# Two-layer trunk with sparse attention, gated convolution, third branch and output projection

A Trainium2 kernel in Tile, and a series of changes to it. Each change is traced through the code, then its result is given.

Each layer projects normalized activations through chunks of weight units: a unit is loaded by DMA, split into a high and a low F32R part, and multiplied in three products into a PSUM accumulator. Generators for indexing, attention, convolution norm and matrix mixtures are kept in `stages`, and transposes in `turns`; `background` advances both between units. In `combine`, the remaining projections and the three branch products alternate with `strassen` generators, which compute gate blocks from seven half-size block products held in two `mm` tiles and one lent accumulator. Most gate blocks go through DRAM tiles in `gates` and are loaded back by `paced`. Slots of each tag and the tracked dependences between tiles order the engines, with `issue_after` and priorities shaping the schedule.

## The inputs

The reference program's inputs, by name, type and shape:

~~~text
x: float32 [1, 256, 2048]
norm_w: float32 [2, 2048]
w_in: float32 [2, 2048, 18064]
conv_w: float32 [2, 31, 1, 1024]
conv_b: float32 [2, 1024]
conv_ln_w: float32 [2, 1024]
conv_ln_b: float32 [2, 1024]
w_a_out: float32 [2, 1024, 2048]
w_b_out: float32 [2, 1024, 2048]
w_c_out: float32 [2, 1024, 2048]
w_out: float32 [2, 2048, 2048]
final_norm_w: float32 [2048]
~~~

## The kernel

This version passes the check below. Parts that the changes do not touch are left out, as marked.

~~~python
from contextlib import ExitStack, nullcontext
from functools import partial
import concourse.bass as bass
import concourse.tile as tile
from concourse import mybir
from concourse._compat import with_exitstack
F32 = mybir.dt.float32
F32R = mybir.dt.float32r
U16 = mybir.dt.uint16
AF = mybir.ActivationFunctionType
ALU = mybir.AluOpType
AX = mybir.AxisListType
P = 128
S = 256
NT = S // P
D = 2048
KD = D // P
CW = 1024
KC = CW // P
DEPTH = 2
NH = 8
NIH = 16
TOPK = 64
TAPS = 31
PRE = 2
URGENT = 10 ** 6
EPS = 1e-6
NEG = -1e30
TAKEN = -3e38
RATES = (2.35, 2.35, 2.35, 2.35)
TURN = (8, 8)
EARLY = (4, 6)
LATE = (6, 6)
MERGED = ((3, 7), (3, 6), (3, 5))
FAST = ((2, 0), (2, 1), (0, 0), (0, 1))
SCALE = float(128 ** -0.5)
WI_SCALE = float(16 ** -0.5 * 128 ** -0.5)
O_QA, O_KA, O_VA, O_ZA = 0, 1024, 1280, 1536
O_QI, O_KI, O_WI = 2560, 4608, 4736
O_UA, O_UG, O_ZB = 4752, 5776, 6800
O_QC, O_KC, O_VC, O_ZC, O_G = 7824, 8848, 9872, 10896, 11920
P_CW, P_CB, P_LW, P_LB, P_END = 0, 248, 256, 264, 272
C_NW, C_X, C_ID, C_ONE, C_CB, C_SM, C_UP, C_COS, C_SIN, C_PR = (
    0, 32, 544, 672, 800, 1056, 1184, 1312, 1568, 1824)
C_END = C_PR + DEPTH * P_END
@with_exitstack
def trunk(ctx: ExitStack, tc: tile.TileContext, x, xt, w_in, w_a, w_b, w_c, w_out,
          fnw, consts, out):
    nc = tc.nc
    cp = ctx.enter_context(tc.tile_pool(name="consts", bufs=1))
    wp = ctx.enter_context(tc.tile_pool(name="weights", bufs=1))
    sp = ctx.enter_context(tc.tile_pool(name="slots", bufs=1))
    tp = ctx.enter_context(tc.tile_pool(name="temps", bufs=1))
    dp = ctx.enter_context(tc.tile_pool(name="scratch", bufs=1, space=bass.MemoryType.DRAM))
    ap = ctx.enter_context(tc.tile_pool(name="acc", bufs=1, space=bass.MemoryType.PSUM))
    mp = ctx.enter_context(tc.tile_pool(name="mm", bufs=2, space=bass.MemoryType.PSUM))
    cst = cp.tile([P, C_END], F32, name="cst")
    xin = x.rearrange("(t p) d -> p t d", p=P)
    first = [None]
    def queued():
        return tc.issue_after(first[0].ins) if first[0] is not None else nullcontext()
    idle = tp.tile([P, P], F32, tag="dg", bufs=1, name="idle")
    nc.vector.memset(idle, 0.0)
    eps = cp.tile([P, 1], F32, name="eps")
# ... lines 65 to 68 left out
    upper_r, ones_r = (cp.tile([P, P], F32R, name=n) for n in ("upper_r", "ones_r"))
    def heads(a, n):
        return a.unsqueeze(1).to_broadcast([a.shape[0], n, a.shape[-1]])
# ... lines 72 to 76 left out
    uid = [0]
    def nm(s):
        uid[0] += 1
        return f"{s}_{uid[0]}"
    def slot(dt=F32):
        return sp.tile([P, KC, S], dt, tag="s8", bufs=12, name=nm("s8"))
    def big():
        return [slot(), slot()]
    def at(b, k):
        return b[k // KC][:, k % KC, :]
    def parts(n, own=()):
        own = list(own)
        return own + [slot(F32R).rearrange("p (k w) t -> p k w t", w=2) for _ in range(n // 4 - len(own))]
    def part(b, i, k, n=1, ts=slice(0, S)):
        return b[k // 4][:, k % 4:k % 4 + n, i, ts]
    def hi(b, k, n=1, ts=slice(0, S)):
        return part(b, 0, k, n, ts)
    def lo(b, k, n=1, ts=slice(0, S)):
        return part(b, 1, k, n, ts)
    def split_at(b, k, n, src, ts=slice(0, S)):
        split(hi(b, k, n, ts), lo(b, k, n, ts), src)
    def mm_tile():
        return mp.tile([P, 1024], F32, tag="mm", name=nm("mm"))
    turn_of = [0]
    lent = [None]
    def acc_tile():
        turn_of[0] = 1 - turn_of[0] if lent[0] is None else 1 - lent[0]
        return ap.tile([P, 2, 512], F32, tag=("acc", "acd")[turn_of[0]], name=nm("acc"))
    def lend():
        lent[0] = 1 - turn_of[0]
        return ap.tile([P, 2, 512], F32, tag=("acc", "acd")[lent[0]], name=nm("acc"))[:, 0, :]
    def t4(dt=F32):
        return tp.tile([P, 1024], dt, tag="t4", bufs=8, name=nm("t4"))
    def ev():
        return tp.tile([P, 512], F32, tag="ev", bufs=3, name=nm("ev"))
    def small(w=16, bufs=8):
        return tp.tile([P, w], F32, tag=f"sm{w}", bufs=bufs, name=nm("sm"))
    waiting = []
    count = [0]
    stages = []
    def advance(e):
        try:
            e[1] = count[0] + next(e[0])
        except StopIteration:
            (stages if e in stages else turns).remove(e)
    turns = []
    def background(mm):
        for es in (turns, [e for e in stages if e[2]()][:wide[0]]):
            due = sorted((e for e in es if e[1] <= count[0]), key=lambda e: (e[3], e[1]))
            for e in due[:pace[0]]:
                with tc.issue_after(mm.ins), tc.issue_after(lows[0].ins), tc.issue_after(highs[0].ins):
                    advance(e)
    def settle():
        while turns:
            advance(turns[0])
    def words(slots):
        if slots:
            both = sp.tile([P, 4096], U16, tag="s8", bufs=12, name=nm("s8"))
            return both[:, :2048], both[:, 2048:]
        return tuple(tp.tile([P, 2048], U16, tag="t4", bufs=8, name=nm("t4")) for _ in range(2))
    def turn_in(src, dst, then=None, slots=True, turn=TURN, early=False):
        own, cols = words(slots)
        rows = own.rearrange("p (t w d) -> p t w d", t=NT, w=2)
        s16 = src.bitcast(U16).rearrange("p t (d w) -> p t d w", w=2)
        with tc.high_priority():
            for i in range(2):
                nc.scalar.copy(rows[:, :, i, :], s16[:, :, :, i])
        def steps():
# ... lines 145 to 163 left out
            if hasattr(more, "send"):
                yield from more
        entry = [steps(), count[0], lambda: True, 0]
        turns.append(entry)
        advance(entry)
        return entry
    def start(gen, ready=lambda: True, rank=0):
        stages.append([gen, 0, ready, rank])
        return stages[-1]
    def finish():
        while stages:
            advance(stages[0])
    every = [1]
    pace = [1]
    wide = [2]
    sums = []
    def add_taps():
        while sums:
            sums.pop(0)()
    def drain(after):
        with tc.issue_after(after.ins):
            add_taps()
        if waiting and waiting[0][0] <= 0 and count[0] % every[0] == 0:
            with tc.issue_after(highs[0].ins):
                for f in waiting.pop(0)[1]:
# ... lines 189 to 191 left out
    def flush():
        while waiting:
            for f in waiting.pop(0)[1]:
                f()
            add_taps()
        add_taps()
    newest = [None]
    landed = [None]
    lows = [None]
    highs = [None]
    def paced(dst, src, **kw):
        mark, copy = small(3, 12), small(5, 4)
        with tc.high_priority():
            nc.scalar.copy(mark, landed[0][:, 0, 0:3])
        seen = nc.gpsimd.tensor_copy(copy[:, :3], mark)
        with tc.issue_after(seen.ins):
            nc.gpsimd.dma_start(dst, src, **kw)
    def operands(shape):
        return tuple(wp.tile(shape, F32R, tag=t, bufs=3, name=nm(t)) for t in ("wh", "wl"))
    def load_unit(w, k0, kn, segs, dst=None):
        n = sum(c for _, c in segs)
        raw = wp.tile([P, kn, n], F32, tag="raw", bufs=6, name=nm("raw"))
        if dst is None:
            dst = operands([P, kn, n])
        count[0] += 1
        with tc.high_priority():
            o = 0
            for c0, c in segs:
                src = w[k0 * P:(k0 + kn) * P, c0:c0 + c].rearrange("(k p) c -> p k c", p=P)
                rows = slice(0, P)
                if count[0] == 2:
                    nc.scalar.dma_start(raw[:64, :, o:o + c], src[:64])
                    rows = slice(64, P)
                with queued():
                    dma = nc.sync.dma_start(raw[rows, :, o:o + c], src[rows])
                if count[0] <= 9:
                    first[0] = dma
                o += c
            if count[0] == 9:
                with queued():
                    first[0] = nc.sync.dma_start(cst[:, C_ID:], consts[:, C_ID:])
        return (raw, *dst)
    def high(u):
        with tc.high_priority():
            highs[0] = nc.scalar.copy(u[1], u[0])
        landed[0] = u[1].bitcast(F32)
    def low(u):
        with tc.high_priority():
            sub = nc.vector.tensor_sub(u[2], u[0], u[1].bitcast(F32))
        lows[0] = sub
        drain(sub)
    def unit(*args, **kw):
        u = load_unit(*args, **kw)
        high(u)
        low(u)
        return u[1:]
    def mult(o, lhsT, rhs, start, stop):
        newest[0] = nc.tensor.matmul(o, lhsT, rhs, start=start, stop=stop, skip_group_check=True)
        return newest[0]
    def chunk_T(w, c0, n, act, nk, t0=0):
        acc = acc_tile()
        nf = n // P
# ... lines 254 to 267 left out
        return acc[:, :nf, :2 * nt]
    def total(acc, dst):
        with tc.high_priority():
            nt = acc.shape[2] // 2
            nc.scalar.copy(dst, acc[:, :, nt:])
            nc.vector.tensor_add(dst, acc[:, :, :nt], dst)
    def summed(acc):
        nf = acc.shape[1]
        v = ev()[:, :nf * acc.shape[2] // 2]
        v3 = v.rearrange("p (f t) -> p f t", f=nf)
        total(acc, v3)
        return v, v3
    def chunk_first(act, units):
        acc = acc_tile()
        for k0 in range(0, KD, 2):
# ... lines 283 to 286 left out
            for m, (n, (k, w_)) in enumerate(order):
                if m == len(ks) and between:
                    between()
                i, j = ((0, 0), (1, 0), (0, 1))[n]
                for t in range(NT):
                    mm = mult(acc[:, t, :], part(act, i, k)[:, 0, t * P:(t + 1) * P], w_[j],
                              k == 0 and n == 0, k == KD - 1 and n == 2)
            background(mm)
        return acc
    def token_products(accs, n, w_, act, k0, ku, nk, ts):
        for i, j in ((0, 0), (1, 0), (0, 1)):
            for t, acc in zip(ts, accs):
                for k in range(ku):
                    a = part(act, i, k0 + k, 1, slice(t * P, (t + 1) * P))[:, 0, :]
                    mm = mult(acc[:, :n], a, w_[j][:, k, :], k0 + k == 0 and i == 0 and j == 0,
                              k0 + k == nk - 1 and j == 1)
        return mm
    def chunk_steps(w, segs, act, nk, ku=2, whole=False):
        acc = acc_tile()
        n = sum(c for _, c in segs)
        accs = [acc[:, t, :] for t in range(NT)]
        for k0 in range(0, nk, ku):
            background(token_products(accs, n, unit(w, k0, ku, segs), act, k0, ku, nk, range(NT)))
            yield k0 + ku == nk
        return acc if whole else accs
    def chunk_W(w, c0, act):
        acc = acc_tile()
        for k0 in range(0, KD, 2):
            background(token_products([acc[:, t, :] for t in range(NT)], 512, unit(w, k0, 2, [(c0, 512)]), act, k0, 2, KD,
                                      range(NT)))
        return acc
    def chunk_N(*args, **kw):
        steps = chunk_steps(*args, **kw)
        while True:
            try:
                next(steps)
            except StopIteration as e:
                return e.value
    def rsqrt_mean(ssum, n, buf=None):
        w_ = ssum.shape[-1]
        if buf is None:
            buf = small(8)[:, :4 * w_]
        if not isinstance(buf, tuple):
            buf = tuple(buf[:, i * w_:(i + 1) * w_] for i in range(4))
        r, m, a, b = buf
        with tc.high_priority(offset=URGENT):
            nc.scalar.activation(r, ssum, AF.Sqrt, scale=1.0 / n, bias=eps)
            nc.vector.tensor_scalar(m, ssum, 1.0 / n, EPS, op0=ALU.mult, op1=ALU.add)
            nc.vector.reciprocal(r, r)
            nc.vector.tensor_mul(a, r, r)
            nc.vector.scalar_tensor_tensor(b, m, -0.5, a, op0=ALU.mult, op1=ALU.mult)
            nc.vector.scalar_tensor_tensor(r, b, 1.5, r, op0=ALU.add, op1=ALU.mult)
        return r
    def warm_sqrt():
        d = small(1, 2)
        tc.keep_in_program_order(nc.scalar.activation(d, eps, AF.Sqrt))
    def diag_cols(r):
        dg = tp.tile([P, S], F32, tag="dg", bufs=1, name=nm("dg"))
        with tc.high_priority(offset=URGENT):
            for t in range(NT):
                nc.vector.tensor_scalar(dg[:, t * P:(t + 1) * P], ident, r[:, t:t + 1], None, op0=ALU.mult)
        return dg
    def split(h, l, src):
        nc.scalar.copy(h, src)
        nc.vector.tensor_sub(l, src, h.bitcast(F32))
    def pair(n):
        return tuple(tp.tile([P, n], F32R, tag=t, bufs=2, name=nm(t)) for t in ("ph", "pl"))
    def rope(acc, dst, halves=None):
        a, a3 = summed(acc)
        nh, nt = a3.shape[1:]
# ... lines 357 to 367 left out
    def complete(e):
        while e in stages or e in turns:
            advance(e)
    def gate_steps(c0, o, b, w, hx, done, park=None, slots=(True, True), turn=TURN, need=(), ks=(0, 4)):
        def gated(k, z, v):
            for e in need:
                complete(e)
            nc.scalar.activation(v, z, AF.Silu)
            yield 1
            nc.vector.scalar_tensor_tensor(z, v, 0.5, o[:, k:k + 4, :], op0=ALU.mult, op1=ALU.mult)
            yield 1
            if park is None:
                b.extend(parts(4))
                h_, l_ = hi(b, k, 4), lo(b, k, 4)
            else:
                h_, l_ = v.bitcast(F32R), z.bitcast(F32R)
            nc.scalar.copy(h_, z)
            yield 1
            nc.vector.tensor_sub(l_, z, h_.bitcast(F32))
            if park is not None:
                for i, v_ in enumerate((h_, l_)):
                    nc.gpsimd.dma_start(park[:, k:k + 4, i], v_)
        for k in ks:
            a = yield from chunk_steps(w, [(c0 + k * P, 512)], hx, KD, whole=True)
            done.append(turn_in(a, None, partial(gated, k), slots[k // 4], turn))
    def gate(*args, **kw):
        done = []
        for _ in gate_steps(*args, done, **kw):
            pass
        return done
# ... lines 398 to 412 left out
    def x_squares(xc, ssq, q, ts, offset=URGENT):
        n = xc[0].shape[-1]
        sq = ev()
        with tc.high_priority(offset=offset):
            for xt, t in zip(xc, ts):
                nc.scalar.activation(sq[:, :n], xt, AF.Square, accum_out=ssq[:, t, q:q + 1])
    def x_turn(xc, ps=None, k0=0, k1=4):
        if ps is None:
            ps = mm_tile().rearrange("p (k t) -> p k t", t=S)
        for kk in range(k0, k1):
            for i in range(NT):
                nc.tensor.transpose(ps[:, kk, i * P:(i + 1) * P], xc[:, i, kk * P:(kk + 1) * P], ident)
        return ps
    def x_parts(ps, xn, k, nw, n):
        xT, ux = xn
        xs = xT[k // KC][:, k % KC:k % KC + n, :]
        nc.vector.tensor_mul(xs, ps, nw[:, k:k + n].unsqueeze(2).to_broadcast([P, n, S]))
        split_at(ux, k, n, xs)
    def ssq_total(ssq):
        s = small(2)[:, :ssq.shape[1]]
        with tc.high_priority(offset=URGENT):
            nc.vector.reduce_sum(s, ssq, axis=AX.X)
        return s
    x1 = dp.tile([NT, P, D], F32, name="x1")
    parked = [dp.tile([P, KC, 2, S], F32R, name=f"parked{b}") for b in range(3)]
    gates = [dp.tile([NT, P, D], F32, name=f"gates{b}") for b in range(3)]
    xn = (big(), parts(KD))
    def load_x(k):
        with tc.high_priority(offset=URGENT), queued():
            dma = nc.sync.dma_start(xn[0][k // KC][:, k % KC:k % KC + 2, :], xt[:, k:k + 2, :])
        first[0] = dma
# ... lines 444 to 449 left out
    for layer in range(DEPTH):
# ... lines 451 to 455 left out
        rb = tp.tile([P, S], F32, tag="rb", bufs=1, name=nm("rb"))
        seg = [[(O_UG, 512)], [(O_UA, 512)]]
        with tc.manual_schedule(engines={nc.vector.engine}), ExitStack() as order:
            def x_pair(k, xT=xT, layer=layer):
                if layer == 0 and k == 0:
                    return cst[:, C_X:C_ID].rearrange("p (k t) -> p k t", k=2)
                return xT[k // KC][:, k % KC:k % KC + 2, :]
# ... lines 463 to 472 left out
            def low_x(i):
                k = i * 2
                xs = x_pair(k)
                nc.vector.tensor_sub(lo(hx, k, 2), xs, hi(hx, k, 2).bitcast(F32))
            def spread(v):
                rps = mm_tile()
                with tc.high_priority(offset=URGENT), tc.issue_after(newest[0].ins):
                    nc.tensor.matmul(rps[:, :S], ones, v, start=True, stop=True)
                nc.scalar.copy(rb, rps[:, :S])
            def roots(v):
                rps = mm_tile()
                with tc.high_priority(offset=URGENT), tc.issue_after(newest[0].ins):
                    for t in range(NT):
                        nc.tensor.matmul(rps[:, t:t + 1], v[:, t * P:(t + 1) * P], ones[:, :1], start=True, stop=True)
                state["r"] = rsqrt_mean(rps[:, :NT], D)
                state["dg"] = diag_cols(state["r"])
# ... lines 489 to 506 left out
            def load(n=1):
                for _ in range(n):
                    if todo:
                        loaded.append(load_unit(w, *todo.pop(0)))
            def convert(n=1):
                for _ in range(n):
                    if loaded:
                        u = loaded.pop(0)
                        high(u)
                        low(u)
                        ready.append(u)
            def advance_units(k0):
                load()
                convert()
                return next_unit(k0), None
            def next_unit(k0):
                _, wh, wl = ready.pop(0)
                return [(k0 + k, (wh[:, k, :], wl[:, k, :])) for k in range(wh.shape[1])]
            state = {}
            def x_high(k):
                for j in range(k, k + 2):
                    nc.scalar.activation(hi(ux, j)[:, 0, :], x_pair(k)[:, j - k, :], AF.Copy, scale=nw[:, j:j + 1])
            def x_low(k):
                for j in range(k, k + 2):
                    nc.vector.scalar_tensor_tensor(lo(ux, j)[:, 0, :], x_pair(k)[:, j - k, :], nw[:, j:j + 1],
                                                   hi(ux, j)[:, 0, :].bitcast(F32), op0=ALU.mult, op1=ALU.subtract)
# ... lines 533 to 575 left out
                    def between():
                        step(2)
                        load_x(6)
                        load()
# ... lines 580 to 618 left out
        for j in range(2):
# ... lines 620 to 634 left out
            def begin(j=j, yT=yT, cv=cv, pr=pr):
                for q in reversed(range(TAPS)):
                    waiting.append([4, [partial(taps, yT, cv, pr, j * 4, q)]])
                    if q % 8 == 0:
                        waiting.append([4, []])
            turn_in(u, yT[:, j * 4:j * 4 + 4, :], begin, turn=(TURN, EARLY)[j == 0], early=True)
        qcT = slot()
# ... lines 642 to 653 left out
        def diag(b):
            return (b[:, :512].rearrange("p (h t) -> p h t", h=2)[:, :, 0:P],
                    b[:, 512:768].rearrange("p (h t) -> p h t", h=2))
# ... lines 657 to 714 left out
        ki = tp.tile([P, 2 * S], F32R, tag="ki", bufs=1, name=nm("ki")).rearrange("p (i c t) -> p i c t", i=2, c=1)
# ... lines 716 to 775 left out
        def chosen(sc, bs, cb):
            for n in range(TOPK // 8):
                m8 = small(8)[-sc.shape[0]:]
                nc.vector.max(m8, sc)
                nc.vector.match_replace(sc, m8, sc, TAKEN)
                if n % 2:
                    yield 1
            nc.vector.tensor_scalar(bs, sc, -2e38, NEG, op0=ALU.is_gt, op1=ALU.mult)
            nc.vector.tensor_tensor(bs, bs, cb, op=ALU.min)
        def early(b, j):
            for _ in early_steps(b, j):
                pass
        three = ((0, 0), (0, 1), (1, 0))
        def index_near(qa2=qa2, ki=ki, wp_=wp_, bias=bias):
            cb = cst[:, C_CB + P:C_CB + S]
            sc = tp.tile([P, S], F32, tag="sc", bufs=2, name=nm("sc"))
            bs = tp.tile([P, S], F32, tag="bias", bufs=2, name=nm("bias"))
            nc.vector.tensor_copy(sc[:, :P], cb)
            nc.vector.memset(sc[:TOPK, :P], 0.0)
            for g in range(2):
                ps = mm_tile()
                for q in range(4):
                    h = g * 8 + q * 2
                    for e in rotated[:g * 2 + 2]:
                        complete(e)
                    for n, (i, j) in enumerate(three):
                        nc.tensor.matmul(ps[:, q * P:(q + 1) * P], qa2[:, i, h:h + 2, :], ki[:, j, 0, :P],
                                         start=n == 0, stop=n == 2)
                rl = t4()
                nc.scalar.activation(rl[:, :4 * P], ps[:, :4 * P], AF.Relu)
                yield 1
                for q in range(4):
                    nc.vector.scalar_tensor_tensor(sc[:, :P], rl[:, q * P:(q + 1) * P],
                                                   wp_[:, g * 4 + q:g * 4 + q + 1], sc[:, :P],
                                                   op0=ALU.mult, op1=ALU.add)
            near, even = sc[TOPK:, :P], sc[TOPK:, P:]
            nc.scalar.copy(even, sc[:TOPK, :P])
            nc.vector.tensor_add(near, near, even)
            nc.vector.tensor_copy(bs[:TOPK, :P], cb[:TOPK])
            yield 1
            yield from chosen(near, bs[TOPK:, :P], cb[TOPK:])
            bias[0] = bs
        def index_far(qb2=qb2, ki=ki, wi=wi, bias=bias):
            cb = cst[:, C_CB:C_CB + S]
            sc = tp.tile([P, S], F32, tag="sc", bufs=2, name=nm("sc"))
            bs = tp.tile([P, S], F32, tag="bias", bufs=2, name=nm("bias"))
            for g in range(NIH // 4):
                ps = mm_tile()
                complete(rotated[g])
                for q in range(4):
                    for n, (i, j) in enumerate(three):
                        nc.tensor.matmul(ps[:, q * S:(q + 1) * S], qb2[i][:, g * 4 + q, :], ki[:, j, 0, :],
                                         start=n == 0, stop=n == 2)
                rl = t4()
                nc.scalar.activation(rl, ps, AF.Relu)
                yield 1
                for q in range(4):
                    hd = g * 4 + q
                    nc.vector.scalar_tensor_tensor(sc, rl[:, q * S:(q + 1) * S], wi[:, 1, hd:hd + 1],
                                                   cb if hd == 0 else sc, op0=ALU.mult, op1=ALU.add)
            yield 1
            yield from chosen(sc, bs, cb)
            bias[1] = bs
        every[0] = 3
        start(index_far())
        start(index_near())
        def early_steps(b, j):
            a = yield from chunk_steps(w, [(O_G + b * D + j * 512, 512)], hx, KD)
            sg_ = t4().rearrange("p (t d) -> p t d", t=NT)
            with tc.high_priority():
                for t in range(NT):
                    nc.scalar.activation(sg_[:, t, :], a[t], AF.Tanh, scale=0.5)
            nc.gpsimd.dma_start(gates[b][:, :, j * 512:(j + 1) * 512].rearrange("t p d -> p t d"), sg_)
        def attend(t, c, qaT=qaT, kaT=kaT, va=va, bias=bias):
            n = (t + 1) * P
            ts_ = slice(t * P, (t + 1) * P)
            ps = mm_tile()
            for q in range(4):
                nc.tensor.matmul(ps[:, q * n:(q + 1) * n], qaT[:, c * 4 + q, ts_], kaT[:, c, :n],
                                 start=True, stop=True)
            lg = t4()
            l3 = lg[:, :4 * n].rearrange("p (h s) -> p h s", h=4)
            nc.vector.scalar_tensor_tensor(l3, ps[:, :4 * n].rearrange("p (h s) -> p h s", h=4), SCALE,
                                           heads(bias[t][:, :n], 4), op0=ALU.mult, op1=ALU.add)
            mx, sm = small(4), small(4)
            nc.vector.tensor_reduce(mx, l3, op=ALU.max, axis=AX.X, negate=True)
            yield 1
            for q in range(4):
                nc.scalar.activation(l3[:, q, :], l3[:, q, :], AF.Exp, bias=mx[:, q:q + 1],
                                     accum_out=sm[:, q:q + 1])
            yield 1
            nc.vector.reciprocal(sm, sm)
            nc.vector.tensor_mul(l3, l3, sm.unsqueeze(2).to_broadcast([P, 4, n]))
            own, cols = words(False)
            rows = own.rearrange("p (s w q k) -> p s w q k", s=NT, w=2, q=4)
            s16 = l3.bitcast(U16).rearrange("p q (s k w) -> p s q k w", k=P, w=2)
# ... lines 872 to 900 left out
        def conv_norm(cv=cv, pr=pr):
            work = t4()
            ph_ = pair(512)[0]
            def fold(w_, first, second):
                w4 = w_.rearrange("p (c t) -> p c t", c=4)
                nc.vector.tensor_add(w4, first, second)
                nc.vector.tensor_add(w_[:, :512], w_[:, :512], w_[:, 512:])
                nc.vector.tensor_add(w_[:, :S], w_[:, :S], w_[:, S:2 * S])
                h, l = ph_[:, :S], ph_[:, S:2 * S]
                nc.scalar.activation(h, w_[:, :S], AF.Copy, scale=1.0 / CW)
                nc.vector.scalar_tensor_tensor(l, w_[:, :S], 1.0 / CW, h.bitcast(F32), op0=ALU.mult, op1=ALU.subtract)
            def means():
                ps = mm_tile()
                for i in range(2):
                    nc.tensor.matmul(ps[:, :S], ones_r, ph_[:, i * S:(i + 1) * S], start=i == 0, stop=i == 1)
                return ps
            fold(work, cv[:, :4, :], cv[:, 4:, :])
            yield 5
            ps = means()
            sq = [t4().rearrange("p (c t) -> p c t", c=4) for _ in range(2)]
            for i in range(2):
                cs = cv[:, i * 4:i * 4 + 4, :]
                nc.vector.tensor_sub(cs, cs, heads(ps[:, :S], 4))
                nc.scalar.activation(sq[i], cs, AF.Square)
                yield 1
            fold(work, *sq)
            yield 5
            vs = means()
            r = rsqrt_mean(vs[:, :S], 1, t4())
            for i in range(2):
                cs = cv[:, i * 4:i * 4 + 4, :]
                yield 1
                nc.vector.tensor_mul(cs, cs, heads(r, 4))
                yield 1
                for c in range(4):
                    cc = i * 4 + c
                    lw, lb = pr[:, P_LW + cc:P_LW + cc + 1], pr[:, P_LB + cc:P_LB + cc + 1]
                    nc.scalar.activation(cs[:, c, :], cs[:, c, :], AF.Silu, bias=lb, scale=lw)
        normed = start(conv_norm(), lambda: not waiting and not sums, 1)
        for j in range(2):
            pace[0] = 1 + j // 2
            early(1, j)
        mix = [slot(F32R).rearrange("p a b -> p (a b)").rearrange("p (k i t) -> p k i t", k=KC, i=2)
               for _ in range(4)]
        def mixtures():
            for h in range(2):
                f = []
                for u in range(2):
                    v = t4().rearrange("p (k t) -> p k t", k=4)
                    nc.vector.tensor_add(v, hx[2 * u + h][:, :, 0, :].bitcast(F32), hx[2 * u + h][:, :, 1, :].bitcast(F32))
                    f.append(v)
                (a11, a21), (a12, a22) = ((v[:, :, :P], v[:, :, P:]) for v in f)
                m1, m2 = (t4().rearrange("p (n k t) -> p n k t", n=2, k=4) for _ in range(2))
                yield 1
                for n, (o, x_, y_, op) in enumerate((
                        (m1[:, 0], a21, a22, ALU.subtract), (m1[:, 1], m1[:, 0], a11, ALU.subtract),
                        (m2[:, 0], a12, m1[:, 1], ALU.add), (m2[:, 1], a11, a21, ALU.subtract))):
                    nc.vector.tensor_tensor(o, x_, y_, op=op)
                    split(mix[n][:, 4 * h:4 * h + 4, 0, :], mix[n][:, 4 * h:4 * h + 4, 1, :], o)
                    yield 1
        start(mixtures(), rank=1)
        pace[0] = 2
        gated = {2: gate(O_ZC, qcT, [], w, hx, park=parked[2], slots=(True, False))}
        gated[0] = []
        za = gate_steps(O_ZA, qaT, [], w, hx, gated[0], park=parked[0], slots=(False, False), turn=LATE, need=sparse)
        for _ in range(KC):
            next(za)
        gb = []
        fast = FAST
        gated[1] = []
        zb = gate_steps(O_ZB, cv, gb, w, hx, gated[1], slots=(False, False), turn=LATE, need=[normed])
        flush()
        mg = []
        def turn(j, mg=mg):
            yield 3
            ps = mm_tile().rearrange("p (k t) -> p k t", t=S)
            for kk in range(4):
                for t in range(NT):
                    nc.tensor.transpose(ps[:, kk, t * P:(t + 1) * P], mg[j // 2][:, j % 2, t, kk * P:(kk + 1) * P],
                                        ident)
            mx[j], = parts(4)
            with tc.high_priority():
                split_at(mx, j * 4, 4, ps)
        mx = [None] * 4
        def turned(j, z, v):
            split_at(mx, j * 4, 4, z)
        back = []
        def unpark(b):
            for e in gated[b]:
                complete(e)
            g = parts(KC)
            back[:0] = [partial(paced, g[k // 4][:, k % 4], parked[b][:, k]) for k in range(KC)]
            return g
        kind = [0]
        def combine():
            kind[0] = 2
            yield from za
            yield from early_steps(1, 2)
            yield from early_steps(1, 3)
            finish()
            pace[0], wide[0] = 1, 2
            yield from zb
            mg.extend(v.rearrange("p a b -> p (a b)").rearrange("p (j t d) -> p j t d", j=2, t=NT) for v in big())
            for e in gated[1]:
                complete(e)
            gx = gb
            for n, b in enumerate((1, 2, 0)):
                if n == 1:
                    kind[0] = 3
                    gx = unpark(2)
                if n == 2:
                    gx = ahead
                kind[0] = min(n, 1)
                for j in range(4):
                    if n == 1 and j == 3:
                        ahead = unpark(0)
                    need = (b, j // 2) if (b, j // 2) in fast else None
                    if need != fast[-1]:
                        sg_ = t4().rearrange("p (t d) -> p t d", t=NT)
                        fetch(need, partial(paced, sg_, gates[b][:, :, j * 512:(j + 1) * 512].rearrange("t p d -> p t d")))
                    y = yield from chunk_steps((w_a, w_b, w_c)[b][layer], [(j * 512, 512)], gx, KC, whole=True)
                    if need == fast[-1]:
                        sg_ = fetch(need, lambda: kept_res[j % 2])
                    with tc.high_priority():
                        dst = mg[j // 2][:, j % 2]
                        if n == 0:
                            nc.vector.scalar_tensor_tensor(dst, sg_, 1.0, y, op0=ALU.add, op1=ALU.mult)
                        else:
                            nc.vector.scalar_tensor_tensor(sg_, sg_, 1.0, y, op0=ALU.add, op1=ALU.mult)
                            if n == 1:
                                nc.gpsimd.dma_start(dst, sg_, accum_op=ALU.add)
                            else:
                                nc.vector.tensor_add(dst, dst, sg_)
                    if n == 2 and j < 3:
                        mx[j], = parts(4)
                        turn_in(mg[j // 2][:, j % 2], None, partial(turned, j), False, MERGED[j])
                    elif n == 2:
                        start(turn(j))
        kept_res = []
        def fetch(need, f):
            while need is not None and any(g == need for g, _ in fast_):
                advance_fast()
            if need is not None and need != fast[-1]:
                while back:
                    back.pop(0)()
            return f()
        def mixed(n):
            return lambda i, k: mix[n][:, k, i, :]
        def plain(t, k0):
            return lambda i, k: part(hx, i, k0 + k, 1, slice(t * P, (t + 1) * P))[:, 0, :]
        def product(o, act, u, w_, onto=False):
            for n, (i, j) in enumerate(((0, 0), (1, 0), (0, 1))):
                for k in range(2):
                    mult(o, act(i, 2 * u + k), w_[j][:, k, :], u == 0 and n == 0 and k == 0 and not onto,
                         u == 3 and n == 2 and k == 1)
        def summands(a_, b_, op=ALU.add, dst=None):
            o = t4().rearrange("p (k c) -> p k c", k=2) if dst is None else dst
            with tc.high_priority(), tc.issue_after(lows[0].ins):
                nc.vector.tensor_tensor(o, a_, b_, op=op)
            return o
        def halves(src):
            u = (src, *operands([P, 2, 512]))
            high(u)
            low(u)
            return u[1:]
        def strassen(b, jj):
            c0 = O_G + b * D + jj * 1024
            kept = []
            pa, pb = mm_tile(), mm_tile()
            o1, o7, o5, o6 = pa[:, :512], pa[:, 512:], pb[:, :512], pb[:, 512:]
            o3 = lend()
            def place(k0, c, u):
                return w[(k0 + 2 * u) * P:(k0 + 2 * u + 2) * P, c0 + c:c0 + c + 512].rearrange("(k p) c -> p k c", p=P)
            def block(k0, c, u):
                return load_unit(w, k0 + 2 * u, 2, [(c0 + c, 512)], dst=(None, None))[0]
            def firsts(u):
                pair_ = block(0, 0, u), block(0, 512, u)
                return *pair_, summands(*pair_)
            b11, b12, s5 = firsts(0)
            yield 1
            for u in range(4):
                product(o1, plain(0, 0), u, halves(b11))
                yield 1
                product(o5, mixed(0), u, halves(s5))
                b22 = block(KC, 512, u)
                s6 = tp.tile([P, 1024], F32, tag=("ph", "pl")[u % 2], bufs=2, name=nm("s6")).rearrange(
                    "p (k c) -> p k c", k=2)
                summands(s5, b22, dst=s6)
                yield 2
                product(o6, mixed(1), u, halves(s6))
                s7 = summands(b12, b22)
                yield 2
                product(o3, mixed(2), u, halves(b22))
                kept.append(s6)
                paced(s6, place(KC, 0, u), accum_op=ALU.add)
                yield 1
                product(o7, mixed(3), u, halves(s7))
                if u < 3:
                    b11, b12, s5 = firsts(u + 1)
                yield 2
            res = [t4().rearrange("p (t d) -> p t d", t=NT) for _ in range(2)]
            c11, c21, c12, c22 = (r[:, t, :] for r in res for t in range(NT))
            with tc.high_priority():
                nc.scalar.copy(c11, o1)
                nc.vector.tensor_add(c21, o6, c11)
                nc.vector.tensor_sub(c12, o5, c21)
                nc.vector.tensor_sub(c22, c12, o7)
                nc.vector.tensor_add(c12, o3, c12)
                nc.scalar.activation(c22, c22, AF.Tanh, scale=0.5)
                nc.scalar.activation(c12, c12, AF.Tanh, scale=0.5)
            lent[0] = None
            yield 3
            for u in range(4):
                product(o1, plain(0, KC), u, halves(block(KC, 0, u)), True)
                yield 1
                product(o7, plain(1, KC), u, halves(kept[u]), True)
                yield 1
            with tc.high_priority():
                nc.scalar.activation(c11, o1, AF.Tanh, scale=0.5)
                nc.vector.tensor_add(c21, o7, c21)
                nc.scalar.activation(c21, c21, AF.Tanh, scale=0.5)
            if (b, jj) == fast[-1]:
                kept_res.extend(res)
                return
            for q in range(2):
                j = jj * 2 + q
                back.extend(partial(paced, gates[b][t, :, j * 512:(j + 1) * 512], res[q][:, t, :])
                            for t in range(NT))
            yield 3
        fast_ = [((b, jj), strassen(b, jj)) for b, jj in fast]
        def advance_fast():
            try:
                return next(fast_[0][1])
            except StopIteration:
                fast_.pop(0)
                return 0
        owed = 0
        for ends in combine():
            owed += RATES[kind[0]]
            for _ in range(2):
                if back:
                    back.pop(0)()
            if not stages:
                least = 2 if ends and lent[0] is not None else 0
                while (owed >= 0 or least > 0) and fast_:
                    least -= 1
                    owed -= advance_fast()
        last = layer == DEPTH - 1
        warm_sqrt()
        if last:
            ssq = small(10).rearrange("p (t j) -> p t j", t=NT)
            xf = [slot(), slot()]
            xfr = [v.rearrange("p a b -> p (a b)") for v in xf]
            fw = slot()
            fwr = fw.rearrange("p a b -> p (a b)")
            nc.sync.dma_start(fwr, fnw.partition_broadcast(P))
        else:
            ssq = small(8).rearrange("p (t j) -> p t j", t=NT)
            xn = (big(), parts(KD))
        nwn = cst[:, C_NW + (DEPTH - 1) * KD:C_NW + DEPTH * KD]
        def residual(c0, n):
            xc = t4()[:, :NT * n].rearrange("p (t d) -> p t d", t=NT)
            if layer == 0:
                nc.sync.dma_start(xc, xin[:, :, c0:c0 + n])
            else:
                nc.sync.dma_start(xc, x1[:, :, c0:c0 + n].rearrange("t p d -> p t d"))
            return xc
        def emit_x(xc, accs, q, c0, ts):
# ... lines 1169 to 1172 left out
            if last:
                sq = ev()
                for t in ts:
                    with tc.high_priority(offset=URGENT):
                        nc.scalar.activation(sq[:, :n], xc[:, t, :], AF.Square, accum_out=ssq[:, t, q:q + 1])
                    nc.vector.tensor_mul(xfr[t][:, c0:c0 + n], xc[:, t, :], fwr[:, c0:c0 + n])
            else:
                x_squares([xc[:, t, :] for t in ts], ssq, q, ts)
                if q < 3:
                    turn_in(xc, None, lambda z, v: x_parts(z, xn, c0 // P, nwn, 4), False, MERGED[2])
        def store_x(xc, c0):
            if not last:
                n = xc.shape[-1]
                nc.scalar.dma_start(x1[:, :, c0:c0 + n].rearrange("t p d -> p t d"), xc)
# ... lines 1187 to 1236 left out
def kernel(x, norm_w, w_in, conv_w, conv_b, conv_ln_w, conv_ln_b, w_a_out, w_b_out, w_c_out, w_out,
# ... lines 1238 to 1241 left out
    def col(a, k):
        return np.asarray(a).reshape(DEPTH, k, P).transpose(2, 0, 1)
# ... lines 1244 to 1253 left out
    for name, a in ins.items():
        a = np.ascontiguousarray(a)
        arrays[f"in_{name}_dram"] = a
        args.append(nc.dram_tensor(f"in_{name}_dram", a.shape, mybir.dt.from_np(a.dtype), kind="ExternalInput").ap())
    args.append(nc.dram_tensor("out_0_dram", (S, D), F32, kind="ExternalOutput").ap())
# ... lines 1259 to 1263 left out
~~~

## The check

Each version is built for the chip and then run in the instruction-level simulator with its race detector on. The run must end, and the outputs must be finite and agree with the reference within bounds. A version can fail by a data race (a PSUM bank conflict among them), a semaphore race, a deadlock, NaN or inf, wrong values, a read of memory that it has not written, or a refusal by the build. The simulator fills memory that was never written with NaN and refuses most reads of bytes that still belong to an earlier tile. Tile gives a tile its slot at its first write; tiles of one tag take their slots in the order in which the code first writes them, while other ready work may be reordered; a deadlock over slots is found when the kernel is built.

## Change 1, to the kernel above

~~~diff
--- before.py
+++ after.py
@@ -27,12 +27,12 @@
 EPS = 1e-6
 NEG = -1e30
 TAKEN = -3e38
-RATES = (2.35, 2.35, 2.35, 2.35)
+RATES = (1.85, 1.85, 1.8, 1.9)
 TURN = (8, 8)
 EARLY = (4, 6)
 LATE = (6, 6)
 MERGED = ((3, 7), (3, 6), (3, 5))
-FAST = ((2, 0), (2, 1), (0, 0), (0, 1))
+FAST = ((2, 0), (0, 0), (0, 1))
 SCALE = float(128 ** -0.5)
 WI_SCALE = float(16 ** -0.5 * 128 ** -0.5)
 O_QA, O_KA, O_VA, O_ZA = 0, 1024, 1280, 1536
~~~

The change lowers `RATES` and takes `(2, 1)` out of `FAST`, which leaves three `strassen` products. Two things are to be checked: whether column blocks 2 and 3 of `gates[2]` are written before `combine` loads them through `paced`, and whether the remaining `strassen` generators finish, and `back` is emptied, before `fetch` hands over their results.

In the kernel above, `strassen(b, jj)` queues stores to `gates[b][t, :, j * 512:(j + 1) * 512]` with `j = jj * 2 + q`, so the entry `(2, 1)` was the writer of blocks 2 and 3 of `gates[2]`. The three entries left give blocks 0 and 1 of `gates[2]`, blocks 0 and 1 of `gates[0]`, and `kept_res` for `(0, 1)`. The printed `early` and `early_steps` calls all have `b` equal to 1, and the diff adds none.

In `combine`, `n` equal to 1 means `b` is 2. At `j` equal to 2, `(b, j // 2)` is `(2, 1)`, which is not in `fast`, so `need` is None. `fetch` then skips both of its loops and `paced` loads 256 by 512 values that nothing wrote into `sg_`.

The second place holds: for `(2, 0)` and `(0, 0)`, `fetch` advances until the entry is popped and empties `back`, and `(0, 1)` is popped before `kept_res` is indexed. Lower `RATES` only shift steps into `fetch`. The unwritten block alone poisons the result.

Verdict: it produces NaN or inf.

Result: the version produced NaN or inf.

~~~text
NonfiniteError: gates2_88 has 131072 nan elements, 100%
~~~

## Change 2, to the kernel above

~~~diff
--- before.py
+++ after.py
@@ -27,12 +27,12 @@
 EPS = 1e-6
 NEG = -1e30
 TAKEN = -3e38
-RATES = (2.35, 2.35, 2.35, 2.35)
+RATES = (1.85, 1.85, 1.8, 1.9)
 TURN = (8, 8)
 EARLY = (4, 6)
 LATE = (6, 6)
 MERGED = ((3, 7), (3, 6), (3, 5))
-FAST = ((2, 0), (2, 1), (0, 0), (0, 1))
+FAST = ((2, 0), (0, 0), (0, 1))
 SCALE = float(128 ** -0.5)
 WI_SCALE = float(16 ** -0.5 * 128 ** -0.5)
 O_QA, O_KA, O_VA, O_ZA = 0, 1024, 1280, 1536
@@ -937,7 +937,7 @@
                     lw, lb = pr[:, P_LW + cc:P_LW + cc + 1], pr[:, P_LB + cc:P_LB + cc + 1]
                     nc.scalar.activation(cs[:, c, :], cs[:, c, :], AF.Silu, bias=lb, scale=lw)
         normed = start(conv_norm(), lambda: not waiting and not sums, 1)
-        for j in range(2):
+        for j in range(4):
             pace[0] = 1 + j // 2
             early(1, j)
         mix = [slot(F32R).rearrange("p a b -> p (a b)").rearrange("p (k i t) -> p k i t", k=KC, i=2)
@@ -959,7 +959,6 @@
                     split(mix[n][:, 4 * h:4 * h + 4, 0, :], mix[n][:, 4 * h:4 * h + 4, 1, :], o)
                     yield 1
         start(mixtures(), rank=1)
-        pace[0] = 2
         gated = {2: gate(O_ZC, qcT, [], w, hx, park=parked[2], slots=(True, False))}
         gated[0] = []
         za = gate_steps(O_ZA, qaT, [], w, hx, gated[0], park=parked[0], slots=(False, False), turn=LATE, need=sparse)
@@ -970,7 +969,9 @@
         gated[1] = []
         zb = gate_steps(O_ZB, cv, gb, w, hx, gated[1], slots=(False, False), turn=LATE, need=[normed])
         flush()
-        mg = []
+        finish()
+        pace[0], wide[0] = 1, 2
+        mg = [v.rearrange("p a b -> p (a b)").rearrange("p (j t d) -> p j t d", j=2, t=NT) for v in big()]
         def turn(j, mg=mg):
             yield 3
             ps = mm_tile().rearrange("p (k t) -> p k t", t=S)
@@ -995,12 +996,8 @@
         def combine():
             kind[0] = 2
             yield from za
-            yield from early_steps(1, 2)
-            yield from early_steps(1, 3)
-            finish()
-            pace[0], wide[0] = 1, 2
             yield from zb
-            mg.extend(v.rearrange("p a b -> p (a b)").rearrange("p (j t d) -> p j t d", j=2, t=NT) for v in big())
+            yield from early_steps(2, 2)
             for e in gated[1]:
                 complete(e)
             gx = gb
@@ -1008,6 +1005,7 @@
                 if n == 1:
                     kind[0] = 3
                     gx = unpark(2)
+                    yield from early_steps(2, 3)
                 if n == 2:
                     gx = ahead
                 kind[0] = min(n, 1)
@@ -1140,7 +1138,7 @@
             for _ in range(2):
                 if back:
                     back.pop(0)()
-            if not stages:
+            if True:
                 least = 2 if ends and lent[0] is not None else 0
                 while (owed >= 0 or least > 0) and fast_:
                     least -= 1
~~~

The change drops `(2, 1)` from `FAST`, lowers `RATES`, computes all `gates[1]` blocks early and two `gates[2]` blocks inside `combine`, calls `finish` before `combine`, and lets `strassen` advance without testing `stages`. Two things are to be checked: whether no other `mm_tile` is first written while `strassen` holds `pa` and `pb`, and whether blocks 2 and 3 of `gates[2]` are written before `paced` reads them.

`mm_tile` has two slots, and an open `strassen` holds both as `pa` and `pb`. Of the other printed generators that take one, `index_far`, `index_near`, `attend` and `conv_norm` belong to the stages started before `combine`. `finish()` now stands after `flush()` and runs `while stages: advance(stages[0])` before `combine` begins, so their tiles are written and read ahead of the first `advance_fast`, and `mixtures` has filled `mix`. `turn(3)` starts only at `n == 2`, `j == 3`, after `fetch` for `(0, 1)` has popped the last entry of `fast_`. No printed rival is first written while `pa` and `pb` are open.

`early_steps(2, 2)` stores block 2 of `gates[2]` after `zb`, and `early_steps(2, 3)` stores block 3 at `n == 1`, ahead of the `j` loop. That loop loads them at `j` 2 and 3, where `need` is None. Both stores precede the loads on one DRAM tile, so the tracked dependence orders them. With four blocks from `for j in range(4)`, two each from `(2, 0)` and `(0, 0)`, and two in `kept_res`, all twelve blocks have a writer.

Verdict: it passes the check.

Result: the version passed the check.

## Change 3, on top of change 2

~~~diff
--- before.py
+++ after.py
@@ -199,13 +199,13 @@
     landed = [None]
     lows = [None]
     highs = [None]
-    def paced(dst, src, **kw):
+    def paced(dst, src):
         mark, copy = small(3, 12), small(5, 4)
         with tc.high_priority():
             nc.scalar.copy(mark, landed[0][:, 0, 0:3])
         seen = nc.gpsimd.tensor_copy(copy[:, :3], mark)
         with tc.issue_after(seen.ins):
-            nc.gpsimd.dma_start(dst, src, **kw)
+            nc.gpsimd.dma_start(dst, src)
     def operands(shape):
         return tuple(wp.tile(shape, F32R, tag=t, bufs=3, name=nm(t)) for t in ("wh", "wl"))
     def load_unit(w, k0, kn, segs, dst=None):
@@ -1067,8 +1067,6 @@
             pa, pb = mm_tile(), mm_tile()
             o1, o7, o5, o6 = pa[:, :512], pa[:, 512:], pb[:, :512], pb[:, 512:]
             o3 = lend()
-            def place(k0, c, u):
-                return w[(k0 + 2 * u) * P:(k0 + 2 * u + 2) * P, c0 + c:c0 + c + 512].rearrange("(k p) c -> p k c", p=P)
             def block(k0, c, u):
                 return load_unit(w, k0 + 2 * u, 2, [(c0 + c, 512)], dst=(None, None))[0]
             def firsts(u):
@@ -1090,7 +1088,6 @@
                 yield 2
                 product(o3, mixed(2), u, halves(b22))
                 kept.append(s6)
-                paced(s6, place(KC, 0, u), accum_op=ALU.add)
                 yield 1
                 product(o7, mixed(3), u, halves(s7))
                 if u < 3:
@@ -1108,11 +1105,15 @@
                 nc.scalar.activation(c12, c12, AF.Tanh, scale=0.5)
             lent[0] = None
             yield 3
-            for u in range(4):
-                product(o1, plain(0, KC), u, halves(block(KC, 0, u)), True)
-                yield 1
-                product(o7, plain(1, KC), u, halves(kept[u]), True)
-                yield 1
+            for u in range(5):
+                if u < 4:
+                    b21 = block(KC, 0, u)
+                    product(o1, plain(0, KC), u, halves(b21), True)
+                    summands(kept[u], b21, dst=kept[u])
+                    yield 2
+                if u:
+                    product(o7, plain(1, KC), u - 1, halves(kept[u - 1]), True)
+                    yield 1
             with tc.high_priority():
                 nc.scalar.activation(c11, o1, AF.Tanh, scale=0.5)
                 nc.vector.tensor_add(c21, o7, c21)
@@ -1138,11 +1139,8 @@
             for _ in range(2):
                 if back:
                     back.pop(0)()
-            if True:
-                least = 2 if ends and lent[0] is not None else 0
-                while (owed >= 0 or least > 0) and fast_:
-                    least -= 1
-                    owed -= advance_fast()
+            while owed >= 0 and fast_:
+                owed -= advance_fast()
         last = layer == DEPTH - 1
         warm_sqrt()
         if last:
~~~

The change sums `b21` into `kept[u]` on chip instead of by an accumulating DMA, runs the `o7` products one unit behind the `o1` products, and drops the `least` minimum. Two things are to be checked: whether each `kept[u]` holds its complete sum when `halves` reads it, and whether every `strassen` ends before its `gates` blocks or `kept_res` are used.

In the first loop `s6` receives `s5` plus `b22`, that is `b11 + b12 + b22`, and is appended to `kept`. In the second loop, pass `u` writes `summands(kept[u], b21, dst=kept[u])`, which adds the fourth block in place. `halves(kept[u - 1])` appears in pass `u`, one pass after that sum, and passes 1 to 4 cover all four entries. The add and the two reads in `high` and `low` name one tile, so the tracked dependence orders them. `o6` read the old value through `halves(s6)` in the first loop, before the add. Each `kept[u]` is complete when it is split.

For `(2, 0)` and `(0, 0)`, `fetch` runs `advance_fast()` while the entry is in `fast_`, then pops `back` until it is empty, and only then calls the `paced` load. For `(0, 1)` it advances until the entry is gone, by which point `kept_res.extend(res)` has supplied the two tiles that `kept_res[j % 2]` indexes. Neither loop uses `owed` or `least`. Dropping the minimum only moves steps later, and no result is taken early.

Verdict: it passes the check.

Result: the version passed the check.

## Change 4, to the kernel above

~~~diff
--- before.py
+++ after.py
@@ -27,7 +27,7 @@
 EPS = 1e-6
 NEG = -1e30
 TAKEN = -3e38
-RATES = (2.35, 2.35, 2.35, 2.35)
+RATES = (2.6, 2.6, 2.6, 2.6)
 TURN = (8, 8)
 EARLY = (4, 6)
 LATE = (6, 6)
@@ -994,9 +994,9 @@
         kind = [0]
         def combine():
             kind[0] = 2
-            yield from za
             yield from early_steps(1, 2)
             yield from early_steps(1, 3)
+            yield from za
             finish()
             pace[0], wide[0] = 1, 2
             yield from zb
~~~

The change raises `RATES` and runs `early_steps(1, 2)` and `early_steps(1, 3)` in `combine` before the partly advanced `za` resumes. Two things are to be checked: whether the accumulator of `za`'s first chunk can be read by `turn_in` before its tag must be granted again, and whether the order of first writes to `t4` by `early_steps` and `turn_in` lets each tile get a slot.

`for _ in range(KC): next(za)` resumes `za` eight times, and its first chunk has `KD / 2`, eight, yields. The eighth follows the last products, so the accumulator is full, while `return acc` and `turn_in` wait for a ninth resume. `acc_tile` alternates two tags of one slot each while `lent[0]` is None. `early_steps(1, 2)` takes the other tag; `early_steps(1, 3)` needs the tag that `za` still holds. The ninth resume now comes after both.

`za` has `slots=(False, False)`, so the `own` tile of its `turn_in` is a `t4`. The code writes it after the `sg_` of `early_steps(1, 3)`, another `t4`, and tiles of one tag are first written in code order.

The circle closes. The first matmul of `early_steps(1, 3)` waits for the one slot held by `za`. Only the copies in `turn_in` release it. Those write `own`, which must follow `sg_`. `sg_` is first written by Tanh from the very matmuls that wait. Units behind them fill the three `wh` and six `raw` slots, and nothing can move.

Verdict: it deadlocks.

Result: the version deadlocked.

~~~text
DeadlockException: Deadlock detected!
Tile acc_850_4974 (needed by I-4981, InstMatmult from kernel.py::249) is waiting for a slot of tag 'acc' of pool 'acc' (bufs=1); all of that tag's slots are held by acc_777_4567.
Tile wh_863_5050 (needed by I-5053, InstTensorCopy from kernel.py::236) is waiting for a slot of tag 'wh' of pool 'weights' (bufs=3); all of that tag's slots are held by wh_852_4976, wh_857_5005, wh_860_5025.
Tile raw_890_5162 (needed by I-5163, InstDMACopy from kernel.py::226) is waiting for a slot of tag 'raw' of pool 'weights' (bufs=6); all of that tag's slots are held by raw_862_5049, raw_865_5068, raw_871_5093, raw_872_5095, raw_878_5119, raw_889_5160.
If the tiles on a line above must be live at the same time, raise bufs= for their tag or give some of them another tag.
  line 1259, in kernel: with tile.TileContext(nc) as tc:
~~~

## Change 5, to the kernel above

~~~diff
--- before.py
+++ after.py
@@ -27,7 +27,7 @@
 EPS = 1e-6
 NEG = -1e30
 TAKEN = -3e38
-RATES = (2.35, 2.35, 2.35, 2.35)
+RATES = (2.6, 2.6, 2.6, 2.6)
 TURN = (8, 8)
 EARLY = (4, 6)
 LATE = (6, 6)
@@ -958,8 +958,7 @@
                     nc.vector.tensor_tensor(o, x_, y_, op=op)
                     split(mix[n][:, 4 * h:4 * h + 4, 0, :], mix[n][:, 4 * h:4 * h + 4, 1, :], o)
                     yield 1
-        start(mixtures(), rank=1)
-        pace[0] = 2
+        mixing = start(mixtures(), rank=1)
         gated = {2: gate(O_ZC, qcT, [], w, hx, park=parked[2], slots=(True, False))}
         gated[0] = []
         za = gate_steps(O_ZA, qaT, [], w, hx, gated[0], park=parked[0], slots=(False, False), turn=LATE, need=sparse)
@@ -994,9 +993,9 @@
         kind = [0]
         def combine():
             kind[0] = 2
-            yield from za
             yield from early_steps(1, 2)
             yield from early_steps(1, 3)
+            yield from za
             finish()
             pace[0], wide[0] = 1, 2
             yield from zb
~~~

The change raises `RATES`, removes `pace[0] = 2`, names the `mixtures` stage entry, and runs two `early_steps` in `combine` before the partly advanced `za` resumes. Two things are to be checked: whether the accumulator of `za`'s first chunk can be released before its tag is needed again, and whether `mixtures` at the remaining pace has written all of `mix` before `strassen` reads it.

Eight `next(za)` calls consume the eight yields of the first `za` chunk, since `KD` is 16 and `ku` is 2. All its products are written, but `turn_in`, its only reader, is called at the ninth resume. That resume now follows two `early_steps`. Each accumulator tag has one slot and `acc_tile` alternates them while `lent[0]` is None, so the first `early_steps` uses the free tag and the second comes back to the tag of `za`.

The second one's matmuls therefore wait for the copies in `turn_in`. Those copies write `own`, a `t4` because `slots[0]` is False. In code order `own` comes after the second `sg_`, also a `t4`, so it cannot be written first. `sg_` waits for Tanh on the accumulator whose matmuls are blocked. One slot, three waits, and the circle is closed; stalled units then use up `wh` and `raw`.

The other place holds. `mixing` is only a name, `pace[0]` stays 1, and `if not stages:` keeps `strassen` back until `mixtures` has made its eight `split` calls. The deadlock stands regardless.

Verdict: it deadlocks.

Result: the version deadlocked.

~~~text
DeadlockException: Deadlock detected!
Tile wh_845_4958 (needed by I-4961, InstTensorCopy from kernel.py::236) is waiting for a slot of tag 'wh' of pool 'weights' (bufs=3); all of that tag's slots are held by wh_832_4887, wh_837_4912, wh_840_4935.
Tile acc_830_4885 (needed by I-4892, InstMatmult from kernel.py::249) is waiting for a slot of tag 'acc' of pool 'acc' (bufs=1); all of that tag's slots are held by acc_773_4541.
Tile raw_878_5117 (needed by I-5120, InstDMACopy from kernel.py::226) is waiting for a slot of tag 'raw' of pool 'weights' (bufs=6); all of that tag's slots are held by raw_844_4957, raw_850_4986, raw_854_5012, raw_861_5036, raw_865_5062, raw_872_5092.
If the tiles on a line above must be live at the same time, raise bufs= for their tag or give some of them another tag.
  line 1258, in kernel: with tile.TileContext(nc) as tc:
~~~
